# A change to a kernel

A Trainium2 kernel in raw Bass. Each change is traced through the code before it is run; then its result is given, and at the end why.

## The inputs

From the reference program:

~~~python
D_MODEL = 1024
BATCH = 1
SEQ = 256
DEPTH = 2
CHUNK = 64
N_MIXERS = 2
LRU_WIDTH = D_MODEL
LRU_BLOCKS = 8
LRU_BLOCK = LRU_WIDTH // LRU_BLOCKS
CONV_WIDTH = 4
LRU_C = 8.0
FOX_HEADS = 16
FOX_HEAD_DIM = D_MODEL // FOX_HEADS
Q_BLOCK = 2 * CHUNK
D_FF = 7 * D_MODEL // 2
N_EXPERTS = 8
TOP_K = 2
RMS_EPS = 1e-6
N_LRU = (DEPTH + 1) // 2
N_FOX = DEPTH // 2
N_DENSE = (DEPTH + 1) // 2
N_MOE = DEPTH // 2
kernel_name = "hybrid_rglru_fox_moe_trunk"
_drawn_inputs = setup_inputs
def setup_inputs(seed: int = 0) -> dict:
    key = jax.random.key(seed)
    ks = jax.random.split(key, 24)
    f32 = jnp.float32
    nrm = lambda k, shape, s: jax.random.normal(k, shape, f32) * s
    D = D_MODEL
    u = jax.random.uniform(ks[8], (N_LRU, LRU_WIDTH), f32, minval=0.9, maxval=0.999)
    a0 = u ** (1.0 / LRU_C)
    log_lambda = jnp.log(a0) - jnp.log1p(-a0)
    return {
        "x": nrm(ks[0], (BATCH, SEQ, D), 1.0),
        "norm_mix": 1.0 + nrm(ks[1], (DEPTH, D), 0.01),
        "norm_ffn": 1.0 + nrm(ks[2], (DEPTH, D), 0.01),
        "lru_w_in": nrm(ks[3], (N_LRU, D, 2 * LRU_WIDTH), D ** -0.5),
        "lru_conv_w": nrm(ks[4], (N_LRU, CONV_WIDTH, LRU_WIDTH), CONV_WIDTH ** -0.5),
        "lru_conv_b": nrm(ks[5], (N_LRU, LRU_WIDTH), 0.01),
        "lru_w_a": nrm(ks[6], (N_LRU, LRU_BLOCKS, LRU_BLOCK, LRU_BLOCK), LRU_BLOCK ** -0.5),
        "lru_b_a": nrm(ks[7], (N_LRU, LRU_WIDTH), 0.01),
        "lru_w_x": nrm(ks[9], (N_LRU, LRU_BLOCKS, LRU_BLOCK, LRU_BLOCK), LRU_BLOCK ** -0.5),
        "lru_b_x": nrm(ks[10], (N_LRU, LRU_WIDTH), 0.01),
        "lru_log_lambda": log_lambda,
        "lru_w_out": nrm(ks[11], (N_LRU, LRU_WIDTH, D), LRU_WIDTH ** -0.5),
        "fox_w_in": nrm(ks[12], (N_FOX, D, 4 * D + FOX_HEADS), D ** -0.5),
        "fox_b_f": jax.random.uniform(ks[13], (N_FOX, FOX_HEADS), f32, minval=1.0, maxval=6.0),
        "fox_q_gain": 1.0 + nrm(ks[14], (N_FOX, FOX_HEAD_DIM), 0.01),
        "fox_k_gain": 1.0 + nrm(ks[15], (N_FOX, FOX_HEAD_DIM), 0.01),
        "fox_w_out": nrm(ks[16], (N_FOX, D, D), D ** -0.5),
        "ffn_w_gate": nrm(ks[17], (N_DENSE, D, D_FF), D ** -0.5),
        "ffn_w_up": nrm(ks[18], (N_DENSE, D, D_FF), D ** -0.5),
        "ffn_w_down": nrm(ks[19], (N_DENSE, D_FF, D), D_FF ** -0.5),
        "moe_router": nrm(ks[20], (N_MOE, D, N_EXPERTS), D ** -0.5),
        "moe_w_gate": nrm(ks[21], (N_MOE, N_EXPERTS, D, D_FF), D ** -0.5),
        "moe_w_up": nrm(ks[22], (N_MOE, N_EXPERTS, D, D_FF), D ** -0.5),
        "moe_w_down": nrm(ks[23], (N_MOE, N_EXPERTS, D_FF, D), D_FF ** -0.5),
    }
def setup_inputs(seed=0):
    import zlib
    import numpy as np
    out = dict(_drawn_inputs(seed))
    spreads = {}
    factors = {'lru_b_a': 8.0, 'lru_b_x': 4.031, 'fox_q_gain': 4.012, 'fox_k_gain': 4.042}
    for name, (base, spread) in spreads.items():
        noise = np.random.default_rng([zlib.crc32(name.encode()), seed]).standard_normal(out[name].shape)
        drawn = base * np.exp(spread * noise) if base else spread * noise
        out[name] = __import__('jax').numpy.asarray(drawn.astype(out[name].dtype))
    for name, factor in factors.items():
        out[name] = (out[name] * factor).astype(out[name].dtype)
    return out
~~~

## The kernel

This version passes the check below. Parts that the changes do not touch are left out, as marked.

~~~python
from contextlib import ExitStack
import concourse.bass as bass
from concourse import mybir
P = 128
D = 1024
KT = D // P
T = 256
TT = T // P
F = 3584
CW = 512
UK = 4
FC = F // CW
H = 16
HD = D // H
E = 8
# ... lines 16 to 20 left out
HR = 4
LR = 3
RR = 6
# ... lines 24 to 27 left out
N_FOXOUT = N_FOX + 16
N_MOE = N_FOXOUT + 4
F32 = mybir.dt.float32
F32R = mybir.dt.float32r
I32 = mybir.dt.int32
ALU = mybir.AluOpType
ACT = mybir.ActivationFunctionType
AX_X = mybir.AxisListType.X
def base(c):
    return 0 if c == 0 else 4 + 6 * (c - 1)
def down(c):
    return base(c + 1) + 4 if c < FC - 1 else FFN_UNITS - 2
SLOTS = 32
STRIPS = P // SLOTS
STRIP = F // STRIPS
GROUPS = (3, 2)
ALL = sum(GROUPS)
HELD = [n * SLOTS for n in GROUPS]
FIRST_SLOT = (0, HELD[0])
PIECES = ((0, 0, CW), (1, CW, STRIP - CW))
QUARTER = D // STRIPS
ROWS = F // P
PLACE = F
# ... lines 51 to 57 stand in the diff
LARGE, SMALL, EARLIER = range(3)
EARLY = 4
FIRST = 1
def at(count, per, i):
# ... lines 62 to 78 stand in the diff
        self.before = len(OPENING_UNITS) + (ahead - 1) * PAIR_UNITS if ahead else 0
        self.place = {unit: n for n, unit in enumerate(units)}
    def units(self, n):
        return at(N_MOE + self.before + n, PAIR_UNITS, self.i)
    def through(self, kind, job, n):
        return self.units(self.place[kind, job, n] + 1)
    def nth(self, n, per=1):
# ... lines 86 to 102 stand in the diff
    turn, of = (place - RR, LR) if place < RR + LR else (place - RR - LR, HR)
    return max(n for n in range(N_MOE) if n % of == turn)
OPENING, SECOND = Group(None, 0, OPENING_UNITS), Group(None, 1)
BOTH = E // 2
ROUNDS = 3
LOOPS, LOOPS_MAX = BOTH - 3, ROUNDS * BOTH - 3
NC = ROUNDS * E
def hybrid_trunk(nc, x, norm_mix, norm_ffn, lru_w_in, lru_conv_w, lru_conv_b, lru_w_a, lru_b_a, lru_w_x, lru_b_x,
                 lru_log_lambda, lru_w_out, fox_w_in, fox_b_f, fox_q_gain, fox_k_gain, fox_w_out, ffn_w_gate,
                 ffn_w_up, ffn_w_down, moe_router, moe_w_gate, moe_w_up, moe_w_down, out):
    with ExitStack() as ctx:
        def sem(name):
            return ctx.enter_context(nc.semaphore(name))
        def sb(name, shape, dt=F32, where=None):
            return (where or ctx).enter_context(nc.sbuf_tensor(name, shape, dt))
        ps = ctx.enter_context(nc.psum_tensor("ps", [P, 8, CW], F32))
        with ExitStack() as w3:
            xg = sb("xg", [P, KT, sum(HELD)], where=w3)
            sb("xg_gap", [P, (RR + LR + HR) * UK * CW - KT * sum(HELD) - (RING - 1) * PLACE], where=w3)
            ring = sb("ring", [P, RING - 1, PLACE], where=w3)
# ... lines 123 to 131 left out
        with ExitStack() as l3:
            aTS = sb("aTS", [P, ROWS, HELD[SMALL]], where=l3)
            ST = sb("ST", [P, ALL, T], where=l3)
# ... lines 135 to 171 left out
        ids = sb("ids", [P, NC + 1], I32)
        nblk_i = ids[:, NC:NC + 1]
# ... lines 174 to 196 left out
        with ExitStack() as a4:
# ... lines 198 to 201 left out
            aTL = sb("aTL", [P, ROWS, HELD[LARGE]], where=a4)
            yL = sb("yL", [P, GROUPS[LARGE] * QUARTER], where=a4)
            yS = sb("yS", [P, GROUPS[SMALL] * QUARTER], where=a4)
            sb("y_gap", [P, P], where=a4)
            with ExitStack() as g4:
                ring_a = sb("ring_a", [P, PLACE], where=g4)
            gtL = sb("gtL", [P, GROUPS[LARGE], STRIP], where=a4)
            gtS = sb("gtS", [P, GROUPS[SMALL], STRIP], where=a4)
# ... lines 210 to 226 left out
        places = [ring[:, n] for n in range(RING - 1)] + [ring_last[:], ring_a[:], ring_b[:], ring_c[:]]
        gts, aTs, ys = (gtL, gtS), (aTL, aTS), (yL, yS)
        def strip(c):
            return slice(c * SLOTS, (c + 1) * SLOTS)
        def held(g):
            return slice(g * SLOTS, (g + 1) * SLOTS)
        def quarter(n):
            return slice(n * QUARTER, (n + 1) * QUARTER)
# ... lines 235 to 242 left out
        landed = [sem(f"landed{i}") for i in range(RR)]
        hi_done = sem("hi_done")
        lo_done = sem("lo_done")
        used = sem("used")
        x_in, par_in, wax_in, small_in, gb_in = (sem(s) for s in ("x_in", "par_in", "wax_in", "small_in", "gb_in"))
        consts, pow_done, gx_done = sem("consts"), sem("pow_done"), sem("gx_done")
        par_T, xn_T, gate_r, gate_i, f_mm, f_cum, f_T, qk_T, scored, probs_T, pv_done, o_T, routed, slotted = (
            sem(s) for s in ("par_T", "xn_T", "gate_r", "gate_i", "f_mm", "f_cum", "f_T", "qk_T", "scored",
                             "probs_T", "pv_done", "o_T", "routed", "slotted"))
        sumsq, h_hi, lam_exp, small_hi, xp_in, gelu, sig_r, sig_i, a_exp, th_done, mult_done, z_hi = (
            sem(s) for s in ("sumsq", "h_hi", "lam_exp", "small_hi", "xp_in", "gelu", "sig_r", "sig_i", "a_exp",
                             "th_done", "mult_done", "z_hi"))
        f_silu, f_ahi, squared, f_exp, fT_hi_done, qk_done, v_done, g_sig, exped, pT_done, o_hi, w_exp, hn_hi_done = (
            sem(s) for s in ("f_silu", "f_ahi", "squared", "f_exp", "fT_hi_done", "qk_done", "v_done", "g_sig",
                             "exped", "pT_done", "o_hi", "w_exp", "hn_hi_done"))
        chain, par_done, ms_done, xn_done, h_lo, conv_done, lam_neg, lam_done, small_lo, m2_done, z_done, z_lo = (
            sem(s) for s in ("chain", "par_done", "ms_done", "xn_done", "h_lo", "conv_done", "lam_neg", "lam_done",
                             "small_lo", "m2_done", "z_done", "z_lo"))
        x_done, f_act, f_alo, f_neg, f_log, f_negF, fT_lo_done, ssq_done, qn_done, nmax = (
            sem(s) for s in ("x_done", "f_act", "f_alo", "f_neg", "f_log", "f_negF", "fT_lo_done", "ssq_done",
                             "qn_done", "nmax"))
        o_done, o_lo, hn_done, hn_lo_done, picked, w_diff, listed, counted, edges, qkg_done, const_r = (
            sem(s) for s in ("o_done", "o_lo", "hn_done", "hn_lo_done", "picked", "w_diff", "listed", "counted",
                             "edges", "qkg_done", "const_r"))
        m_part, m_gat, m_scat, m_TS = (sem(s) for s in ("m_part", "m_gat", "m_scat", "m_TS"))
# ... lines 268 to 274 stand in the diff
            return w[rows * P:(rows + UK) * P, col * CW:(col + 1) * CW].rearrange("(k p) n -> p k n", p=P)
        def swiglu_units(gate, up, dn):
            def d(c):
                return [(dn, c * UK, j) for j in range(2)]
            for c in range(FC):
                if c:
                    yield from [(gate, 0, c), (gate, UK, c), (up, 0, c), (up, UK, c)]
                else:
                    yield from [(gate, 0, c), (up, 0, c), (gate, UK, c), (up, UK, c)]
                if c:
                    yield from d(c - 1)
            yield from d(FC - 1)
        def front_units():
            for col in (2, 3, 0, 1):
                for rows in (0, UK):
                    yield lru_w_in[0], rows, col
            for rows in (0, UK):
                for col in (0, 1):
                    yield lru_w_out[0], rows, col
            yield from swiglu_units(ffn_w_gate[0], ffn_w_up[0], ffn_w_down[0])
            for col in (0, 1, 2, 3, 4, 6, 5, 7):
                for rows in (0, UK):
                    yield fox_w_in[0], rows, col
            for rows in (0, UK):
                for col in (0, 1):
                    yield fox_w_out[0], rows, col
# ... lines 301 to 309 left out
        def _(sp):
            for t in range(TT):
                sp.dma_start(X[:, t], x[0, t * P:(t + 1) * P, :]).then_inc(x_in, 16)
            for load in par_loads[4:]:
                sp.dma_start(*load).then_inc(par_in2, 16)
            for n, (w, rows, col) in enumerate(front_units()):
                if n == RR:
                    sp.wait_ge(used, 1)
                elif n > RR:
                    sp.wait_ge(lo_done, max(m for m in range(n) if DENSE[m] == DENSE[n]))
                sp.dma_start(raw[:, DENSE[n]].rearrange("p (k n) -> p k n", k=UK), unit_of(w, rows, col)
                             ).then_inc(landed[DENSE[n]], 16)
                if n == 4:
                    sp.dma_start(wax[:, 0], lru_w_a[0].rearrange("h i j -> i h j")).then_inc(wax_in, 16)
                    sp.dma_start(wax[:, 1], lru_w_x[0].rearrange("h i j -> i h j")).then_inc(wax_in, 16)
            def load(group, i, expert):
                kind, job, n = group.table[i]
                dst = places[group.slot(i)]
                if kind == "D":
                    src = expert_w[2][expert].rearrange("o (p r) n -> p (o r n)", r=ROWS)[:, n * PLACE:(n + 1) * PLACE]
                else:
                    src = expert_w["GU".index(kind)][expert, n * P:(n + 1) * P, :].rearrange("o p n -> p (o n)")
                sp.dma_start(dst, src).then_inc(arrived[group.slot(i)], 16)
# ... lines 333 to 339 stand in the diff
                            sp.wait_ge(listed, 1)
                        col = group.col(-1) + 1 if job == EARLIER else group.col() + job
                        experts[job] = bass.ds(sp.value_load(ids[0:1, bass.ds(col, 1)], min_val=0, max_val=E - 1), 1)
                    sp.wait_ge(used, group.free(i))
                    load(group, i, experts[job])
            def dense_done(*places):
                for place in places:
                    n = last_dense(place)
                    if place < RR:
# ... lines 349 to 378 stand in the diff
            loops = sp.value_load(nblk_i[0:1, 0:1], min_val=LOOPS, max_val=LOOPS_MAX)
            with sp.Fori(0, loops) as n:
                pair_loads(Group(n, 2))
            pair_loads(Group(loops, 2))
            pair_loads(Group(loops, 3, LAST_UNITS))
            for n in range(4):
                j, t = n // 2, n % 2
                sp.wait_ge(m_fin, n + 1)
                sp.dma_start(out[0, t * P:(t + 1) * P, j * CW:(j + 1) * CW], X[:, t, j * CW:(j + 1) * CW]
                             ).then_inc(out_done, 16)
            sp.wait_ge(out_done, 64)
        @block.gpsimd
        def _(pool):
            pool.memset(ident[:], 0.0).then_inc(consts, 1)
            pool.memset(upper[:], 1.0).then_inc(consts, 1)
            pool.memset(mask[:], 0.0).then_inc(consts, 1)
            pool.memset(ones[:], 1.0).then_inc(consts, 1)
            pool.memset(mhalf[:], -0.5).then_inc(consts, 1)
            pool.iota(iota[:], [[1, P]], base=1, channel_multiplier=0,
# ... lines 398 to 432 left out
        def _(act):
            nxt = [1]
            def hi_to(n):
                while nxt[0] <= min(n, N_MOE - 1):
# ... lines 437 to 456 left out
            for load in par_loads[0:4]:
                act.dma_start(*load).then_inc(par_in, 16)
# ... lines 459 to 641 left out
            hi_to(N_FOXOUT + 2)
            gate_sigmoid(1)
            hi_to(N_FOXOUT + 3)
            outputs_T_hi(2, 3)
            transposed_hi(3, LEFT)
            stream_squares(3, 0)
            transposed_hi(3, RIGHT)
            stream_squares(3, 1)
            act.wait_ge(pow_done, 12)
            act.wait_ge(hn_done, 2)
            for t in range(TT):
                nc.scalar.activation(hn_hi[:, t], xn[:, t], ACT.Copy, scale=rstd[:, 6 + t:7 + t]
                                     ).then_inc(hn_hi_done, 1)
            def gathered(group, half):
                bank = 6 if group is OPENING and half else 4
                act.wait_ge(m_gat, group.nth(half + 1, 2))
                nc.scalar.activation(xg[:, half * UK:(half + 1) * UK],
                                     ps[:, bank:bank + 2].rearrange("p b (k c) -> p (b k) c", k=2)[:, :, 0:sum(HELD)],
                                     ACT.Copy).then_inc(m_x, 1)
# ... lines 661 to 667 stand in the diff
            def y_copy(job, done):
                act.wait_ge(used, done)
                n = GROUPS[job] * QUARTER
                nc.scalar.activation(ys[job][:], flat(6, n), ACT.Copy).then_inc(m_y, 1)
            def selection_copy(group, job):
                act.wait_ge(m_TS, group.nth(job + 1, 2))
                first, n = (0, GROUPS[LARGE])[job], GROUPS[job]
                nc.scalar.activation(ST[:, first:first + n].rearrange("p a t -> p (a t)"), flat(4, n * T), ACT.Copy
# ... lines 676 to 685 stand in the diff
                    gathered(following, 1)
                y_copy(LARGE, group.through("D", LARGE, PARTS - 1))
            act.wait_ge(w_diff, 1)
            nc.scalar.activation(tv[:, 3], tv[:, 2], ACT.Exp).then_inc(w_exp, 1)
            gathered(OPENING, 0)
            gathered(OPENING, 1)
            pair(OPENING, SECOND)
            pair(SECOND, Group(0, 2))
            act.wait_ge(counted, 1)
            loops = act.value_load(nblk_i[0:1, 0:1], min_val=LOOPS, max_val=LOOPS_MAX)
            with act.Fori(0, loops) as n:
                pair(Group(n, 2), Group(n, 3))
            pair(Group(loops, 2), None)
            end = Group(loops, 3, LAST_UNITS)
            y_copy(SMALL, end.units(len(LAST_UNITS)))
        @block.tensor
        def _(pe):
            mm = nc.tensor.matmul
            def tokens_unit(m, b, src, k0, tiles, dst, first, last, steps=range(UK), between=None):
                pe.wait_ge(lo_done, at(m, FFN_UNITS, b))
                for k in steps:
                    for t in range(tiles):
# ... lines 708 to 711 left out
                        if between is not None:
# ... lines 713 to 790 left out
            def z_unit(i, steps=range(UK)):
                tokens_unit(N_IN + i, None, of_hT, UK * (i // 2), TT, lambda t: ps[:, 2 * (i % 2) + t],
                            i // 2 == 0, i // 2 == 1, steps)
# ... lines 794 to 811 left out
            def ffn_down(c, j, steps=range(UK)):
                tokens_unit(N_FFN + down(c) + j, None,
                            lambda k, t: (fT_hi[:, c % 2, k, t * P:(t + 1) * P],
                                          fT_lo[:, c % 2, k, t * P:(t + 1) * P]),
                            0, TT, lambda t: ps[:, 4 + 2 * j + t], c == 0, c == FC - 1, steps)
# ... lines 817 to 885 left out
            def scores(i, *parts):
                s, p = i // 2, i % 2
                rows = slice(p * HD, (p + 1) * HD)
                for qt in range(TT):
                    for part in range(1 + qt):
# ... lines 891 to 902 left out
                        for n, j in enumerate(js):
                            c = 4 * s + j
                            dst = ps[:, bank, n * w:(n + 1) * w]
                            qs = slice(qt * P, (qt + 1) * P)
# ... lines 907 to 918 left out
            def values(*rounds):
                for r in rounds:
# ... lines 921 to 923 left out
                    for a in range(4):
# ... lines 925 to 927 left out
                        vs = slice(h * HD, (h + 1) * HD)
# ... lines 929 to 932 left out
            def fox_unit(n, *steps):
                tokens_unit(N_FOX + 10 + n, None, of_hT, UK * (n % 2), TT, lambda t: ps[:, 6 + t], n % 2 == 0,
                            n % 2 == 1, steps or range(UK))
            def gated(t, k):
                return sg[k // UK][:, t, (k % UK) * P:(k % UK + 1) * P]
            def out_unit(n, *steps):
                pe.wait_ge(o_lo, 2 * (n // 2) + 2)
                tokens_unit(N_FOXOUT + n, None,
                            lambda k, t: (oT_hi[:, k, t * P:(t + 1) * P], oT_lo[:, k, t * P:(t + 1) * P]),
                            UK * (n // 2), TT, lambda t: ps[:, X_BANKS[n % 2] + t], n // 2 == 0, n // 2 == 1,
                            steps or range(UK))
# ... lines 944 to 1034 left out
            keep_busy(6)
            router(RIGHT).then_inc(routed, 1)
            keep_busy(16)
            pe.wait_ge(picked, 1)
            sel = tk[:, 9]
            mm(ps[:, 7, 64:64 + E], ones[:], sel[:, 0], start=True, stop=False, skip_group_check=True)
            mm(ps[:, 7, 64:64 + E], ones[:], sel[:, 1], start=False, stop=True,
               skip_group_check=True).then_inc(slotted, 1)
            mm(ps[:, 6, 32:32 + E], upper[:], sel[:, 0], start=True, stop=True, skip_group_check=True)
            mm(ps[:, 6, 40:40 + E], ones[:], sel[:, 0], start=False, stop=False, skip_group_check=True)
            mm(ps[:, 6, 40:40 + E], upper[:], sel[:, 1], start=False, stop=True,
               skip_group_check=True).then_inc(slotted, 1)
            keep_busy(20)
            def gather_part(half, bank, h, first, last):
                for k in range(half * UK, (half + 1) * UK):
                    for t in range(TT):
                        ins = mm(ps[:, bank + k % UK // 2, k % 2 * T:(k % 2 + 1) * T], h[:, t, k * P:(k + 1) * P], S[:, t],
                                 start=first and k % 2 == 0 and t == 0, stop=last and t == 1, skip_group_check=True)
                return ins
            def gather(group, half):
# ... lines 1055 to 1065 stand in the diff
                w = places[group.slot(i)]
                pe.wait_ge(arrived[group.slot(i)], group.landed(i))
                for a in range(GROUPS[job]):
                    if n == 0:
                        acc_free(group, kind, job, a)
                    x = xg[:, n, FIRST_SLOT[job] + a * SLOTS:FIRST_SLOT[job] + (a + 1) * SLOTS]
                    for b, first, width in PIECES:
                        for c in range(STRIPS):
                            ins = mm(ps[strip(c), 2 * a + b, 0:width], x, w[:, c * STRIP + first:c * STRIP + first + width],
                                     start=n == 0, stop=n == KT - 1, skip_group_check=True)
                    if n == KT - 1 and a < GROUPS[job] - 1:
                        ins.then_inc(m_part, 1)
                ins.then_inc(used, 1)
            def lowered(group, job, n):
                i, small = group.place["D", job, n], min(job, SMALL)
                pe.wait_ge(arrived[group.slot(i)], group.landed(i))
                at_place = n * PLACE
                for r in range(at_place // D, (at_place + PLACE) // D):
                    for a in range(GROUPS[small]):
                        for c in range(STRIPS):
# ... lines 1086 to 1088 left out
                            ins = mm(ps[strip(c), 6 + a // 2, quarter(a % 2)], aTs[small][:, r, held(a)],
# ... lines 1090 to 1095 left out
            def lowered_earlier(group, steps):
                for n in steps:
                    if n == 0:
                        pe.wait_ge(m_aT, group.nth(0, ALL))
                        pe.wait_ge(m_y, group.nth(-1, 2))
                    lowered(group, EARLIER, n)
            def scatter_group(g, t, dst, first):
                job = int(g >= GROUPS[LARGE])
                a = g - GROUPS[LARGE] * job
                for c in range(STRIPS):
                    ins = mm(dst(t, c), ST[strip(c), g, t * P:(t + 1) * P], ys[job][strip(c), quarter(a)],
                             start=first(t, c) and g == 0, stop=g == ALL - 1, skip_group_check=True)
                return ins
            def scatter(group):
                pe.wait_ge(m_y, group.nth(0, 2))
                pe.wait_ge(m_ST, group.nth(0, 2))
                pe.wait_ge(m_act, group.nth(3, ALL))
                for t in range(TT):
                    for g in range(ALL):
                        ins = scatter_group(g, t, lambda t, c: ps[:, 4 + c, quarter(t)], lambda t, c: t == 0)
                ins.then_inc(m_scat, 1)
            def selection_transposes(group, job):
                for a in range(GROUPS[job]):
                    g = a + GROUPS[LARGE] * job
                    for t in range(TT):
                        for c in range(STRIPS):
# ... lines 1122 to 1160 stand in the diff
                        if n == EARLY:
                            pe.wait_ge(m_ST, group.nth(2, 2))
                            pe.wait_ge(m_S, following.nth(1))
# ... lines 1164 to 1169 stand in the diff
            gather_part(1, 6, hn_hi, True, False)
# ... lines 1171 to 1177 stand in the diff
            with pe.Fori(0, loops) as n:
                pair(Group(n, 2), Group(n, 3))
            last, end = Group(loops, 2), Group(loops, 3, LAST_UNITS)
            pair(last, None)
            def last_scatter(g, t):
                return scatter_group(g, t, lambda t, c: ps[:, LAST_BANKS[t][c][0], quarter(LAST_BANKS[t][c][1])],
                                     lambda t, c: (t, c) != (1, 2))
            lowered_earlier(end, range(2))
            pe.wait_ge(m_ST, last.nth(2, 2))
            for t in range(TT):
                for g in range(GROUPS[LARGE]):
                    last_scatter(g, t)
            lowered_earlier(end, range(2, PARTS))
            pe.wait_ge(m_y, end.nth(0, 2))
            for t in range(TT):
                for g in range(GROUPS[LARGE], ALL):
                    ins = last_scatter(g, t)
                ins.then_inc(m_scat, 1)
        @block.vector
        def _(dve):
# ... lines 1198 to 1207 left out
            def lo_to(n):
                while nxt[0] <= min(n, N_MOE - 1):
# ... lines 1210 to 1278 left out
            for ch in range(2):
                lo_to(2 * ch + 3)
                cs = range(4 * ch, 4 * ch + 4)
                for w in range(CONV):
                    for c in cs:
# ... lines 1284 to 1294 left out
                        elif c == cs[-1]:
                            link(ins)
            lo_to(6)
            def z_to_lo(g):
                cs = slice(4 * g, 4 * g + 4)
# ... lines 1300 to 1315 left out
            for g in range(2):
                cs = slice(4 * g, 4 * g + 4)
# ... lines 1318 to 1379 left out
            for cc in range(5):
# ... lines 1381 to 1383 left out
                if cc < 4:
# ... lines 1385 to 1388 left out
                    for t in range(TT):
                        heads = slice(8 * t, 8 * t + 8)
# ... lines 1391 to 1410 left out
                elif cc < 4:
# ... lines 1412 to 1478 left out
            def gained(j):
                cols = slice(j * CW, (j + 1) * CW)
# ... lines 1481 to 1496 left out
            nc.vector.tensor_scalar(rank[:, 0, FIRST:FIRST + 1], rank[:, 0, FIRST:FIRST + 1], float(2 * E * T), None,
# ... lines 1498 to 1504 left out
            dve.wait_ge(routed, 1)
# ... lines 1506 to 1547 left out
            by_rank(slice(4, 5))
            nc.vector.tensor_copy(in_pairs(ids[:, 0:E]), by_size(ranked[:, 4])).then_inc(listed, 1)
# ... lines 1550 to 1552 left out
            by_rank(slice(0, 2))
# ... lines 1554 to 1570 left out
            def expert_weights():
# ... lines 1572 to 1578 left out
                by_rank(slice(2, 4))
# ... lines 1580 to 1584 left out
                ins.then_inc(m_Sw, 1)
            def expert_lists():
                for n in range(ROUNDS):
                    at_n = slice(n * E, (n + 1) * E)
# ... lines 1589 to 1595 left out
                    if n:
                        nc.vector.tensor_copy(in_pairs(ids[:, at_n]), by_size(ranked[:, 4]))
                counts = vals[:, 5]
                nc.vector.tensor_scalar(srt[:, 0], counts, float(HELD[LARGE]) + 0.5, None, ALU.is_gt)
                nc.vector.tensor_scalar(order[:, 0], counts, float(2 * HELD[LARGE]) + 0.5, None, ALU.is_gt)
                link(nc.vector.tensor_scalar(srt[:, 1], counts, float(HELD[SMALL]) + 0.5, None, ALU.is_gt))
                link(nc.vector.tensor_scalar(srt[:, 1, FIRST:FIRST + 1], counts[:, FIRST:FIRST + 1], 0.0, 1.0, ALU.mult,
# ... lines 1603 to 1611 left out
                link(nc.vector.tensor_tensor(cnt[:, 0:1], cnt[:, 0:1], cnt[:, 3:4], ALU.max))
                nc.vector.tensor_scalar(nblk_i[:], cnt[:, 0:1], float(LOOPS), None, ALU.add).then_inc(counted, 1)
            def one_hot(group, following):
                dve.wait_ge(m_TS, group.nth(2, 2))
                nc.vector.tensor_copy(cols[:], tab[:, :, bass.ds(following.col(), 2)]).then_inc(m_col, 1)
                dve.wait_ge(m_col, group.nth(1))
                for out, done in ((S, m_S), (Sw, m_Sw)):
                    for t in range(TT):
                        for job in range(2):
                            weight = (None, ALU.is_equal) if out is S else (cols[:, TT + t, job:job + 1], ALU.is_equal, ALU.mult)
                            ins = nc.vector.tensor_scalar(out[:, t, FIRST_SLOT[job]:FIRST_SLOT[job] + HELD[job]],
                                                          iota[:, 0:HELD[job]], cols[:, t, job:job + 1], *weight)
                    ins.then_inc(done, 1)
            def accumulate(group):
                dve.wait_ge(m_scat, group.nth(0))
                if group is not SECOND:
                    dve.wait_ge(m_acc, group.nth(-1))
                x = X[:].rearrange("p t (c n) -> p t c n", n=QUARTER)
                nc.vector.tensor_tensor(x, ps[:, 4:8].rearrange("p c (t n) -> p t c n", n=QUARTER), x, ALU.add
                                        ).then_inc(m_acc, 1)
# ... lines 1632 to 1638 stand in the diff
                    nc.vector.tensor_tensor(gts[job][:, a], gts[job][:, a], of_group(a), ALU.mult).then_inc(m_act, 1)
                for a in range(GROUPS[job]):
                    dve.wait_ge(m_act, group.nth((1, 4)[job] + a, ALL))
                    nc.vector.transpose(aTs[job][:, :, held(a)], gts[job][:, a].rearrange("p (q r) -> p r q", r=ROWS)
                                        ).then_inc(m_aT, 1)
            def pair(group, following):
                if group is OPENING:
                    expert_weights()
                    expert_lists()
# ... lines 1648 to 1656 stand in the diff
            loops = dve.value_load(nblk_i[0:1, 0:1], min_val=LOOPS, max_val=LOOPS_MAX)
            with dve.Fori(0, loops) as n:
                pair(Group(n, 2), Group(n, 3))
            last = Group(loops, 2)
            pair(last, None)
            dve.wait_ge(m_acc, last.nth(0))
            for j in range(2):
                for t in range(TT):
                    dve.wait_ge(m_scat, last.nth(2 if j or t else 1))
                    for banks in ([LAST_BANKS[t][2 * j:2 * j + 2]] if (j, t) != (1, 1) else
                                  [LAST_BANKS[t][c:c + 1] for c in (2, 3)]):
                        bank, side = banks[0]
                        c = LAST_BANKS[t].index(banks[0])
                        x = X[:, t, c * QUARTER:(c + len(banks)) * QUARTER].rearrange("p (c n) -> p c n", n=QUARTER)
                        ins = nc.vector.tensor_tensor(x, ps[:, bank:bank + len(banks), quarter(side)], x, ALU.add)
                    ins.then_inc(m_fin, 1)
_INS = ['x', 'norm_mix', 'norm_ffn', 'lru_w_in', 'lru_conv_w', 'lru_conv_b', 'lru_w_a', 'lru_b_a', 'lru_w_x',
        'lru_b_x', 'lru_log_lambda', 'lru_w_out', 'fox_w_in', 'fox_b_f', 'fox_q_gain', 'fox_k_gain', 'fox_w_out',
        'ffn_w_gate', 'ffn_w_up', 'ffn_w_down', 'moe_router', 'moe_w_gate', 'moe_w_up', 'moe_w_down']
_OUTS = [((1, T, D), 'float32')]
def kernel(**inputs):
# ... lines 1678 to 1683 left out
    for name in _INS:
        a = _np.ascontiguousarray(inputs[name])
        arrays[f"in_{name}_dram"] = a
        args.append(nc.dram_tensor(f"in_{name}_dram", a.shape, _mybir.dt.from_np(a.dtype), kind="ExternalInput").ap())
    for i, (shape, dtype) in enumerate(_OUTS):
        dt = _mybir.dt.from_np(_np.dtype(dtype))
        args.append(nc.dram_tensor(f"out_{i}_dram", shape, dt, kind="ExternalOutput").ap())
# ... lines 1691 to 1693 left out
~~~

## The check

Each version is built for the chip and then run in the instruction-level simulator with its race detector on. The run must end, and the outputs must be finite and agree with the reference within bounds. A version can fail by a data race, a semaphore race, a deadlock, NaN or inf, wrong values, a read of memory that it has not written, or a refusal by the build. The simulator fills memory that was never written with NaN and refuses most reads of bytes that still belong to an earlier tile. The race detector takes semaphore waits and drains, with what follows from them, as order. Queue order serves between TensorE's matmuls and transposes, except in the row-tile case below; on another engine it does not order a compute instruction's write after an earlier compute instruction's read, whatever the distance. It also counts as data races, when nothing orders them, two engines on one PSUM bank and 32-partition quadrant, reads included; two matmuls from different row tiles of one tiling mode into one bank and quadrant; and two Pool instructions in which different Q7 cores both read or both write the same 16 partitions, the cores being counted from each operand's start partition. A wait on an engine's compute instruction covers its earlier compute instructions. Most reads of SBUF or PSUM bytes last written under another tensor's name are refused, padding included.

## Change 1, to the kernel above

~~~diff
--- before.py
+++ after.py
@@ -51,7 +51,6 @@
 RING = 8
 PERMANENT = (1, 2, 0, 6, 3, 4, 5, 7)
 BESIDE_A, BESIDE_B, BESIDE_C = RING, RING + 1, RING + 2
-OPENED = (1, 2, BESIDE_B, 0, BESIDE_A, 6, 3, 4, 5, 7, BESIDE_C)
 LATE = 70
 DENSE = [n % RR if n < LATE else n % 2 for n in range(N_MOE)]
 PARTS = D * ROWS // PLACE
@@ -62,17 +61,18 @@
     return count if i is None else i * per + count
 def downs(job, steps):
     return [("D", job, n) for n in steps]
-def pair_units(opening):
-    def sums(kind, job):
-        return [(kind, job, n) for n in range(KT)]
-    early, late = (range(EARLY), range(EARLY, PARTS))
-    return (sums("G", LARGE) + ([] if opening else downs(EARLIER, early)) + sums("U", LARGE)
-            + ([] if opening else downs(EARLIER, late)) + sums("G", SMALL) + downs(LARGE, early)
-            + sums("U", SMALL) + downs(LARGE, range(EARLY, PARTS)))
-OPENING_UNITS, UNITS = pair_units(True), pair_units(False)
+def sums(kind, job):
+    return [(kind, job, n) for n in range(KT)]
+OPENING_UNITS = sums("G", LARGE) + sums("G", SMALL) + sums("U", LARGE) + sums("U", SMALL) + downs(LARGE, range(PARTS))
+UNITS = (sums("G", LARGE) + downs(EARLIER, range(EARLY)) + sums("U", LARGE) + downs(EARLIER, range(EARLY, PARTS))
+         + sums("G", SMALL) + downs(LARGE, range(EARLY)) + sums("U", SMALL) + downs(LARGE, range(EARLY, PARTS)))
 LAST_UNITS = downs(EARLIER, range(PARTS))
 PAIR_UNITS = len(UNITS)
-assert PAIR_UNITS % RING == 0 and len(OPENED) == RING + 3
+ONCE = {OPENING_UNITS.index(("G", LARGE, 3)): BESIDE_A, OPENING_UNITS.index(("U", LARGE, 0)): BESIDE_B,
+        OPENING_UNITS.index(("U", LARGE, 1)): BESIDE_C}
+RINGED = [i for i in range(len(OPENING_UNITS)) if i not in ONCE]
+AHEAD = {*RINGED[0:RING], *ONCE}
+assert PAIR_UNITS % RING == 0 and KT == RING
 class Group:
     def __init__(self, i, ahead, units=UNITS):
         self.i, self.ahead, self.table = i, ahead, units
@@ -86,17 +86,20 @@
         return at(per * self.ahead + n, per, self.i)
     def col(self, later=0):
         return at(2 * (self.ahead + later), 2, self.i)
-    def later(self, i):
-        return self.before + i - len(OPENED)
+    def turn(self, i):
+        if self.ahead:
+            return self.before + i - len(ONCE)
+        return RINGED.index(i)
     def slot(self, i):
-        n = self.later(i)
-        return OPENED[n] if n < 0 else PERMANENT[n % RING]
+        if not self.ahead and i in ONCE:
+            return ONCE[i]
+        return PERMANENT[self.turn(i) % RING]
     def landed(self, i):
-        n = self.later(i)
-        return 16 if n < 0 else at(16 * (n // RING + 2), 16 * PAIR_UNITS // RING, self.i)
+        if not self.ahead and i in ONCE:
+            return 16
+        return at(16 * (self.turn(i) // RING + 1), 16 * PAIR_UNITS // RING, self.i)
     def free(self, i):
-        n = self.later(i)
-        return N_MOE + OPENED.index(PERMANENT[n]) + 1 if n < RING else self.units(i - RING + 1)
+        return self.units(i - RING + 1 if self.ahead else RINGED[self.turn(i) - RING] + 1)
 def last_dense(place):
     if place < RR:
         return max(n for n in range(N_MOE) if DENSE[n] == place)
@@ -268,7 +271,7 @@
         m_silu, m_y, m_ST, m_x = (sem(s) for s in ("m_silu", "m_y", "m_ST", "m_x"))
         m_act, m_aT, m_acc, m_S, m_Sw, m_col, m_tab, m_fin = (
             sem(s) for s in ("m_act", "m_aT", "m_acc", "m_S", "m_Sw", "m_col", "m_tab", "m_fin"))
-        arrived = [sem(f"arrived{i}") for i in range(len(OPENED))]
+        arrived = [sem(f"arrived{i}") for i in range(RING + len(ONCE))]
         out_done, sumsq_v, par_in2, ff_T = sem("out_done"), sem("sumsq_v"), sem("par_in2"), sem("ff_T")
         h_f_done, xn_act = sem("h_f_done"), sem("xn_act")
         def unit_of(w, rows, col):
@@ -333,7 +336,7 @@
             def pair_loads(group):
                 experts = {LARGE: slice(FIRST, FIRST + 1)} if group is OPENING else {}
                 for i, (kind, job, n) in enumerate(group.table):
-                    if group is OPENING and i < len(OPENED):
+                    if group is OPENING and i in AHEAD:
                         continue
                     if job not in experts:
                         if group is OPENING:
@@ -349,30 +352,31 @@
                         sp.wait_ge(lo_done, n)
                     else:
                         sp.wait_ge(used, n + 1)
-            def open_unit(i):
-                load(OPENING, i, slice(FIRST, FIRST + 1))
+            def open_unit(kind, n, job=LARGE, expert=slice(FIRST, FIRST + 1)):
+                load(OPENING, OPENING.place[kind, job, n], expert)
             dense_done(2, 3, 4, 5)
-            open_unit(0)
-            open_unit(1)
+            open_unit("G", 0)
+            open_unit("G", 1)
             sp.wait_ge(scored, 8)
-            open_unit(2)
+            open_unit("U", 0)
             dense_done(0, 1, 2)
-            open_unit(3)
+            open_unit("G", 2)
             sp.wait_ge(o_T, 4)
-            open_unit(4)
+            open_unit("G", 3)
             dense_done(11, 12)
-            open_unit(5)
+            open_unit("G", 4)
             dense_done(6, 7)
-            open_unit(6)
+            open_unit("G", 5)
             dense_done(7, 8, 9)
-            open_unit(7)
+            open_unit("G", 6)
             dense_done(9, 10, 11)
-            open_unit(8)
-            sp.wait_ge(routed, 1)
-            open_unit(9)
+            open_unit("G", 7)
+            sp.wait_ge(listed, 1)
+            small = sp.value_load(ids[0:1, OPENING.col() + SMALL:OPENING.col() + SMALL + 1], min_val=0, max_val=E - 1)
+            open_unit("G", 0, SMALL, bass.ds(small, 1))
             sp.wait_ge(hn_hi_done, 2)
             sp.wait_ge(hn_lo_done, 2)
-            open_unit(10)
+            open_unit("U", 1)
             pair_loads(OPENING)
             pair_loads(SECOND)
             sp.wait_ge(counted, 1)
@@ -661,7 +665,7 @@
             def silus(group, job):
                 for a in range(GROUPS[job]):
                     if a < GROUPS[job] - 1:
-                        act.wait_ge(m_part, group.nth((1, 5)[job] + a, 6))
+                        act.wait_ge(m_part, group.nth((1, 3 if group is OPENING else 5)[job] + a, 6))
                     else:
                         act.wait_ge(used, group.through("G", job, KT - 1))
                     nc.scalar.activation(gts[job][:, a], of_group(a), ACT.Silu).then_inc(m_silu, 1)
@@ -676,10 +680,13 @@
                                      ).then_inc(m_ST, 1)
             def pair(group, following):
                 silus(group, LARGE)
-                if group is not OPENING:
+                if group is OPENING:
+                    silus(group, SMALL)
+                else:
                     y_copy(SMALL, group.through("D", EARLIER, PARTS - 1))
                 selection_copy(group, LARGE)
-                silus(group, SMALL)
+                if group is not OPENING:
+                    silus(group, SMALL)
                 selection_copy(group, SMALL)
                 if following is not None:
                     gathered(following, 0)
@@ -1055,11 +1062,16 @@
                 gather_part(half, 4, hn_hi, True, False)
                 gather_part(half, 4, hn_lo, False, True).then_inc(m_gat, 1)
             def acc_free(group, kind, job, a):
-                if kind == "U":
+                if group is OPENING:
+                    if job == SMALL:
+                        pe.wait_ge(m_silu if kind == "G" else m_act, 1 + a)
+                    elif kind == "U":
+                        pe.wait_ge(m_silu, 4 + a if a < GROUPS[SMALL] else 1 + a)
+                elif kind == "U":
                     pe.wait_ge(m_silu, group.nth((1, 4)[job] + a, ALL))
                 elif job == SMALL:
                     pe.wait_ge(m_act, group.nth(1 + a, ALL))
-                elif group is not OPENING and a < GROUPS[SMALL]:
+                elif a < GROUPS[SMALL]:
                     pe.wait_ge(m_act, group.nth(a - 1, ALL))
             def summed(group, kind, job, n):
                 i = group.place[kind, job, n]
@@ -1122,39 +1134,15 @@
                             ins = mm(ps[strip(c), 4 + a // 2, a % 2 * T + t * P:a % 2 * T + (t + 1) * P], Sw[:, t, held(g)],
                                      ident[:], start=a % 2 == 0 and t == 0, stop=True, skip_group_check=True)
                 ins.then_inc(m_TS, 1)
-            def pair(group, following):
-                for n in range(KT):
-                    if group is OPENING:
-                        if n % UK == 0:
-                            pe.wait_ge(m_x, 1 + n // UK)
-                    elif n == 0:
-                        pe.wait_ge(m_x, group.nth(2, 2))
-                    summed(group, "G", LARGE, n)
-                if group is not OPENING:
-                    lowered_earlier(group, range(EARLY))
-                for n in range(KT):
-                    summed(group, "U", LARGE, n)
-                if group is not OPENING:
-                    lowered_earlier(group, range(EARLY, PARTS))
-                for n in range(KT):
-                    summed(group, "G", SMALL, n)
-                    if n == 1 and group is not OPENING:
-                        scatter(group)
-                    if n == 4:
-                        pe.wait_ge(m_Sw, group.nth(1))
-                        if group is OPENING:
-                            pe.wait_ge(m_act, group.nth(3, ALL))
-                        else:
-                            pe.wait_ge(m_acc, group.nth(0))
-                        selection_transposes(group, LARGE)
-                pe.wait_ge(m_aT, group.nth(GROUPS[LARGE], ALL))
-                for n in range(EARLY):
+            def lowered_large(group, steps):
+                for n in steps:
+                    if n == 0:
+                        pe.wait_ge(m_aT, group.nth(GROUPS[LARGE], ALL))
                     lowered(group, LARGE, n)
                     if n == 1:
                         pe.wait_ge(m_ST, group.nth(1, 2))
                         selection_transposes(group, SMALL)
-                for n in range(KT):
-                    summed(group, "U", SMALL, n)
+            def lowered_with_gather(group, following):
                 for n in range(EARLY, PARTS):
                     lowered(group, LARGE, n)
                     if following is not None and n < EARLY + 2:
@@ -1164,6 +1152,44 @@
                         else:
                             pe.wait_ge(m_x, following.nth(1, 2))
                         gather(following, n - EARLY)
+            def opening_pair():
+                for n in range(KT):
+                    if n % UK == 0:
+                        pe.wait_ge(m_x, 1 + n // UK)
+                    summed(OPENING, "G", LARGE, n)
+                for n in range(KT):
+                    summed(OPENING, "G", SMALL, n)
+                for n in range(KT):
+                    summed(OPENING, "U", LARGE, n)
+                for n in range(KT):
+                    summed(OPENING, "U", SMALL, n)
+                    if n == 4:
+                        pe.wait_ge(m_Sw, 1)
+                        pe.wait_ge(m_act, 3)
+                        selection_transposes(OPENING, LARGE)
+                lowered_large(OPENING, range(EARLY))
+                lowered_with_gather(OPENING, SECOND)
+            def pair(group, following):
+                for n in range(KT):
+                    if n == 0:
+                        pe.wait_ge(m_x, group.nth(2, 2))
+                    summed(group, "G", LARGE, n)
+                lowered_earlier(group, range(EARLY))
+                for n in range(KT):
+                    summed(group, "U", LARGE, n)
+                lowered_earlier(group, range(EARLY, PARTS))
+                for n in range(KT):
+                    summed(group, "G", SMALL, n)
+                    if n == 1:
+                        scatter(group)
+                    if n == 4:
+                        pe.wait_ge(m_Sw, group.nth(1))
+                        pe.wait_ge(m_acc, group.nth(0))
+                        selection_transposes(group, LARGE)
+                lowered_large(group, range(EARLY))
+                for n in range(KT):
+                    summed(group, "U", SMALL, n)
+                lowered_with_gather(group, following)
             pe.wait_ge(m_S, 1)
             pe.wait_ge(hn_hi_done, 2)
             gather_part(0, 4, hn_hi, True, False)
@@ -1171,7 +1197,7 @@
             pe.wait_ge(hn_lo_done, 2)
             gather_part(0, 4, hn_lo, False, True).then_inc(m_gat, 1)
             gather_part(1, 6, hn_lo, False, True).then_inc(m_gat, 1)
-            pair(OPENING, SECOND)
+            opening_pair()
             pair(SECOND, Group(0, 2))
             pe.wait_ge(counted, 1)
             loops = pe.value_load(nblk_i[0:1, 0:1], min_val=LOOPS, max_val=LOOPS_MAX)
@@ -1632,7 +1658,7 @@
             def products(group, job):
                 for a in range(GROUPS[job]):
                     if a < GROUPS[job] - 1:
-                        dve.wait_ge(m_part, group.nth((3, 6)[job] + a, 6))
+                        dve.wait_ge(m_part, group.nth((4 if group is OPENING else 3, 6)[job] + a, 6))
                     else:
                         dve.wait_ge(used, group.through("U", job, KT - 1))
                     dve.wait_ge(m_silu, group.nth((1, 4)[job] + a, ALL))
@@ -1648,9 +1674,12 @@
                 products(group, LARGE)
                 if group is not OPENING:
                     accumulate(group)
+                if group is OPENING:
+                    products(group, SMALL)
                 if following is not None:
                     one_hot(group, following)
-                products(group, SMALL)
+                if group is not OPENING:
+                    products(group, SMALL)
             pair(OPENING, SECOND)
             pair(SECOND, Group(0, 2))
             dve.wait_ge(counted, 1)
~~~

### Trace

1. Hunks in order.
 - Constants: `OPENED` goes. The opening unit table becomes G-large, G-small, U-large, U-small, D-large. `ONCE`, `RINGED` and `AHEAD` appear.
 - `Group`: `turn` replaces `later`; `slot`, `landed` and `free` are rewritten.
 - `arrived`: its length is `RING + len(ONCE)`.
 - SP: the skip becomes `i in AHEAD`. `open_unit` takes names, and place 7 gets the small expert's G0 after `listed`.
 - ACT: opening `silus(SMALL)` moves ahead of the selection copy, with a new `m_part` number.
 - PE: `acc_free` for OPENING, `lowered_large`, `lowered_with_gather`, `opening_pair`; the general `pair` loses its OPENING branches.
 - DVE: opening `products` numbers change, and small products come before `one_hot`.

2. Table sizes. KT = 8 and PARTS = 1024*28/3584 = 8. OPENING_UNITS is 5*8 = 40, as before (8+8+8+4+8+4). UNITS is 48 and 48 % 8 = 0. `KT == RING` holds. `before` for SECOND stays 40, so later `used` targets do not move.

3. Do slots agree with the order of loads? ONCE = {3: A, 16: B, 17: C}. RINGED = 0,1,2,4..15,18..39, which is 37 entries. Turns 0 to 7 are units 0,1,2,4,5,6,7,8 in places 1,2,0,6,3,4,5,7. The `open_unit` calls put G0 in 1, G1 in 2, U0 in B, G2 in 0, G3 in A, G4 in 6, G5 in 3, G6 in 4, G7 in 5, small G0 in 7 and U1 in C. The old calls filled 1,2,B,0,A,6,3,4,5,7,C at the same points. Every place is filled behind the same wait, except place 7.

4. Place 7 waited on `routed`; it now waits on `listed`. DVE executes `dve.wait_ge(routed, 1)` before `.then_inc(listed, 1)`, so the old order is implied. `OPENING.col() + SMALL` is 1, the column `pair_loads` uses for that job, and `ids[:, 0:E]` is written by the instruction that increments `listed`. Later writes to `ids` for n of 1 or more touch other columns. Could SP hold up DVE's list? PE's router and counting matmuls take no ring place, so no cycle forms.

5. Ring reuse. Unit 9 is turn 8, place 1, free at `RINGED[0] + 1` = 1 past N_MOE: unit 0 used. Unit 18 is turn 15, place 7, free at `RINGED[7] + 1` = 9: unit 8 used. Unit 39 is turn 36, place 3, predecessor turn 28 = unit 31, target 32. SECOND unit 0 is turn 37, predecessor turn 29 = unit 32, and `units(-7)` = N_MOE + 33. This agrees.

6. `landed`: turns 0 to 7 want 16, turn 8 wants 32, SECOND unit 0 wants 16*(37//8+1) = 80. Place 4 (PERMANENT index 5) has received turns 5, 13, 21, 29 and 37, five loads, 80. The old form 16*(n//8+2) with n = turn-8 gives the same value for loop groups. Each reload follows the earlier unit's `used`, whose matmul had already waited on the full count, so no two loads share a semaphore in flight.

7. PE order against the table. `opening_pair` runs G-large, G-small, U-large, U-small, then D-large 0..3 and 4..7. Each `summed` gives one `used`, so the unit indices match. All D loads come after U loads in both queues.

8. `m_part` in OPENING: G-large gives 1,2; G-small gives 3; U-large gives 4,5; U-small gives 6. `silus` waits 1,2 and 3; `products` waits 4,5 and 6. The total is still six, so SECOND starts at 7 with the old layout, which its PE order keeps.

9. PSUM accumulators. G-large uses banks 0 to 5. Its a=2 enters banks 4,5 after `m_x` of 1, the ACT copy that emptied them. G-small a uses 2a and 2a+1 and waits for `m_silu` 1+a, the read of large group a. U-large a=0,1 waits for `m_silu` 4,5, the small silus; a=2 waits for 3, the reader of banks 4,5. U-small a waits for `m_act` 1,2, the products that read U-large. All reads precede each overwrite, at n == 0 only, where start is set.

10. Does moving small silu early form a cycle? ACT runs silus L (1..3), then S (4,5), before any `m_TS` wait. PE needs 4 before U-large, and ACT's need for that is `m_part` 3 and `used` through G-small. G-small needs only silus 1 and 2. No cycle here.

11. Selection transposes large write banks 4,5 at U-small n = 4. The waits `m_Sw` 1 and `m_act` 3 cover Sw and the product that read U-large group 2. Small U uses banks 0 to 3 only. ACT then copies ST on `m_TS` 1. The small transposes wait for `m_ST` 1 at D n = 1, and DVE's `one_hot` waits for `m_TS` 2. DVE reaches it after `products(SMALL)`, which needs U-small finished, and PE finished that before D. The gather at n = 4 waits for SECOND's `m_S`, so the chain has no loop.

12. `m_act` order on DVE is 1..3 then 4,5; `m_aT` likewise. `lowered_large` waits for `m_aT` 3 and SECOND's `lowered_earlier` for 5. SECOND's G-large waits for `m_act` 4,5 before banks 0 to 3. These counters keep five per pair.

13. `lowered` large in OPENING writes banks 6,7, last read by `gathered(OPENING, 1)`. PE waited for `m_x` 2 at G-large n = 4. The gather for SECOND writes banks 4,5 after `m_ST` 2, and its copy to `xg` follows U-small's last read through `m_gat`.

14. Once-only places. `ring_a` lies under gtL (2688 elements) and part of gtS (1792). It holds G-large 3, read before `m_part` 1, which ACT waits for before writing gtL; gtS comes after `m_part` 3. The place is therefore dead in time.

15. B and C live longer now: unit 16 rather than 2, and unit 17 rather than 10. Small silus write gtS before U-large reads B and C. Do B or C lie under gtS? Their allocations are in left-out lines, so that is undecided. What gtS's tail past `ring_a` held earlier is also unseen.

16. The general `pair`: `m_x` nth(2,2), scatter at n = 1, `m_acc` at n = 4, `m_aT` before D and the EARLY gathers are all retained. The arithmetic per output is unchanged, with the same groups and weights.

17. Forecast: slots, counts, banks and queues close. The riskiest access is U-large into banks 0 to 3 over the small gates, closed by `pe.wait_ge(m_silu, 4 + a if a < GROUPS[SMALL] else 1 + a)`. The residual doubt is the longer life of B and C against the earlier gtS write. The printed lines show no fault, so a pass is expected.

Verdict before the run: it passes the check (chance of passing: 80 in 100).

### Result

The version passed the check. It also gave the right result on a Trainium2 chip.

## Why change 1 passed

A near version read memory that it had not written, or went out of bounds:

~~~text
RuntimeError: Attempt to read data for sbuf tensor ring_a (id: 76) accessed memory that's potentially conflicting with
  - gtL (line 119, 
~~~

From that version to this one (the hunks that bear on the fault; 2 others are left out):

~~~diff
--- before.py
+++ after.py
@@ -51,5 +51,5 @@
 RING = 8
 PERMANENT = (1, 2, 0, 6, 3, 4, 5, 7)
-BESIDE = (RING + 1, RING, RING + 2)
+BESIDE_A, BESIDE_B, BESIDE_C = RING, RING + 1, RING + 2
 LATE = 70
 DENSE = [n % RR if n < LATE else n % 2 for n in range(N_MOE)]
@@ -69,7 +69,8 @@
 LAST_UNITS = downs(EARLIER, range(PARTS))
 PAIR_UNITS = len(UNITS)
-ONCE = [OPENING_UNITS.index(("U", LARGE, n)) for n in range(len(BESIDE))]
+ONCE = {OPENING_UNITS.index(("G", LARGE, 3)): BESIDE_A, OPENING_UNITS.index(("U", LARGE, 0)): BESIDE_B,
+        OPENING_UNITS.index(("U", LARGE, 1)): BESIDE_C}
 RINGED = [i for i in range(len(OPENING_UNITS)) if i not in ONCE]
-AHEAD = set(RINGED[0:RING] + ONCE)
+AHEAD = {*RINGED[0:RING], *ONCE}
 assert PAIR_UNITS % RING == 0 and KT == RING
 class Group:
@@ -92,5 +93,5 @@
     def slot(self, i):
         if not self.ahead and i in ONCE:
-            return BESIDE[ONCE.index(i)]
+            return ONCE[i]
         return PERMANENT[self.turn(i) % RING]
     def landed(self, i):
@@ -362,18 +363,19 @@
             open_unit("G", 2)
             sp.wait_ge(o_T, 4)
-            open_unit("U", 1)
+            open_unit("G", 3)
             dense_done(11, 12)
-            open_unit("G", 3)
+            open_unit("G", 4)
             dense_done(6, 7)
-            open_unit("G", 4)
+            open_unit("G", 5)
             dense_done(7, 8, 9)
-            open_unit("G", 5)
+            open_unit("G", 6)
             dense_done(9, 10, 11)
-            open_unit("G", 6)
-            sp.wait_ge(routed, 1)
             open_unit("G", 7)
+            sp.wait_ge(listed, 1)
+            small = sp.value_load(ids[0:1, OPENING.col() + SMALL:OPENING.col() + SMALL + 1], min_val=0, max_val=E - 1)
+            open_unit("G", 0, SMALL, bass.ds(small, 1))
             sp.wait_ge(hn_hi_done, 2)
             sp.wait_ge(hn_lo_done, 2)
-            open_unit("U", 2)
+            open_unit("U", 1)
             pair_loads(OPENING)
             pair_loads(SECOND)
~~~

The easiest place to break is the once-only place A, `ring_a`. It is allocated in its own `g4` block, and `gtL` and `gtS` come after that block closes. `gtL` is 3*896 = 2688 elements per partition, and `ring_a` is 3584, so their bytes overlap. By the checker's rule and the message, `ring_a` may be read only before ACT writes `gtL`.

The line that keeps this is `OPENING_UNITS.index(("G", LARGE, 3)): BESIDE_A`. Place A holds gate unit 3. PE reads it at n = 3, while the first silu waits for `m_part` 1, given only at n = 7. The kernel before the change was safe likewise: `OPENED` put unit 4, also a large gate unit, in A.

The near version had `BESIDE = (RING + 1, RING, RING + 2)` with `ONCE` made of U-large 0, 1 and 2, so U-large 1 sat in A. `acc_free` makes U-large wait for `m_silu` 4, so all three large silus have already overwritten `gtL`. The read of U-large 1 therefore fails on every schedule, which fits the message naming `ring_a` and `gtL`.

The reordered accumulators hold by the `m_silu` and `m_act` waits in `acc_free`, and the ring by `turn`, `landed` and `free`.

The trace in hindsight. The forecast was right. Step 14 decided it: it found `ring_a` under `gtL` and closed it with gate unit 3 being read before `m_part` 1, which is the very fault of the near version. Step 15 rested on left-out lines: it left open whether B or C, now read at units 16 and 17, lie under `gtS`, and what `gtS`'s tail past `ring_a` held earlier. The pass settles both for the checker, and the right result on a chip agrees.

To carry over. When a change reorders work or reassigns which unit a reused place holds, check for each place that shares bytes with a later buffer that its last read still comes before that buffer's first write, using the waits in the new order.
